# A change to a kernel

A Trainium2 kernel in raw Bass. Each change is traced through the code before it is run; then its result is given, and at the end why.

## The inputs

From the reference program:

~~~python
D_MODEL = 1024
BATCH = 1
SEQ = 512
DEPTH = 2
DEC_BATCH = 8
DEC_SEQ = 4
PAST_LEN = 512
PAGE_SIZE = 128
N_A_LAYERS = DEPTH // 2
N_B_LAYERS = DEPTH - N_A_LAYERS
D_FF = -(-8 * D_MODEL // (3 * 256)) * 256
CHUNK = 128
D_A = 2 * D_MODEL
A_GROUPS = 8
HEAD_DIM = 64
N_HEADS = D_MODEL // HEAD_DIM
N_KV_HEADS = 4
Q_PER_KV = N_HEADS // N_KV_HEADS
ROPE_DIM = HEAD_DIM // 4
ROPE_THETA = 500000.0
CMP_STRIDE = 16
CMP_LEN = 2 * CMP_STRIDE
SEL_BLOCK = 64
SEL_TOPK = 16
WINDOW = 512
Q_BLOCK = 128
N_BRANCH = 3
EPS = 1e-6
ATTN_SCALE = HEAD_DIM ** -0.5
kernel_name = 'yoco_gmlp_nsa_decode_step'
~~~

The reference program's inputs, by name, type and shape:

~~~text
x_prompt: float32 [1, 512, 1024]
x_sample: float32 [8, 4, 1024]
cache_kv_cmp: float32 [40, 128, 2, 4, 64]
cache_kv_slc: float32 [40, 128, 2, 4, 64]
state_kv_win: float32 [8, 512, 2, 4, 64]
page_table: int32 [8, 4]
norm_mix: float32 [2, 1024]
norm_ffn: float32 [2, 1024]
ffn_w_gate: float32 [2, 1024, 2816]
ffn_w_up: float32 [2, 1024, 2816]
ffn_w_down: float32 [2, 2816, 1024]
a_w_in: float32 [1, 1024, 4096]
a_ln_g: float32 [1, 2048]
a_ln_b: float32 [1, 2048]
a_w_spatial: float32 [1, 8, 128, 128]
a_b_spatial: float32 [1, 8, 128]
a_w_out: float32 [1, 2048, 1024]
kv_norm: float32 [1024]
kv_w: float32 [1024, 1536]
k_norm_cmp: float32 [64]
k_norm_slc: float32 [64]
k_norm_win: float32 [64]
cmp_pos_k: float32 [32, 64]
cmp_pos_v: float32 [32, 64]
cmp_w_k: float32 [32, 64, 64]
cmp_w_v: float32 [32, 64, 64]
b_w_in: float32 [1, 1024, 1072]
b_q_norm: float32 [1, 64]
b_w_out: float32 [1, 1024, 1024]
~~~

## The kernel

This version passes the check below. Parts that the changes do not touch are left out, as marked.

~~~python
import numpy as np
from collections import namedtuple
from contextlib import ExitStack
import concourse.bass as bass
from concourse import mybir
F32 = mybir.dt.float32
F32R = mybir.dt.float32r
I32 = mybir.dt.int32
ALU = mybir.AluOpType
ACT = mybir.ActivationFunctionType
AX = mybir.AxisListType
P = 128
# ... lines 13 to 15 left out
TD = NB * TS
# ... lines 17 to 23 left out
NH, NG, R, HD = 16, 4, 4, 64
NBR = 3
PAST, PAGE = 512, 128
# ... lines 27 to 35 left out
QT = TP // P
# ... lines 37 to 48 left out
A_C = A_SG + 2 * TILE_B
# ... lines 50 to 79 left out
    for bp in range(NB // 2):
# ... lines 81 to 114 left out
        self.use = 0
# ... lines 116 to 123 left out
def build_program(nc, x_prompt, x_sample, cache_kv_cmp, cache_kv_slc, state_kv_win, page_table,
# ... lines 125 to 165 left out
    small = at("small", A_C + 1504, [P, 2, 16])
# ... lines 167 to 193 left out
    kvtok = at("kvtok", A_P2, [P, TT, NBR * 512])
# ... lines 195 to 215 left out
    later = [kvtok[0:64, j, 0:512] for j in range(2)]
    ksq, vcr = kvtok[:, 2, 0:248], kvtok[:, 3, 0:248]
    krs = [kvtok[:, 2, 256:504], kvtok[:, 2, 256:504], at("krs2", A_P0 + 32768, [P, 248])]
# ... lines 219 to 222 left out
    kbd = kvtok[:, 3, 256:384].rearrange("p (a n) -> p a n", a=2)
    vcz = at("vcz", A_P0 + 16384, [P, NG, R, HD])
    PTs = [at(f"PTs{j}", a, [P, 2, PAST]) for j, a in enumerate((A_SG, A_P1 + 17408, A_P1 + 29696))]
    PTc = kvtok[:, 0:QT, 0:NG * P]
# ... lines 227 to 230 left out
    PTn = at("PTn", A_P0 + 8704, [TD, 3, P])
# ... lines 232 to 247 left out
    PS = ctx.enter_context(nc.psum_tensor("PS", [P, 8, 512], F32))
# ... lines 249 to 274 left out
    dstep = sem("vector_steps")
# ... lines 276 to 299 left out
    d_s, d_mx, d_ex = sem("sample_scores"), sem("sample_maxima"), sem("sample_exp")
    d_pt, d_ptd, d_pta, d_o, d_oe, d_ot, d_oh = (
# ... lines 302 to 359 left out
    WIDE = PAIRS // 2
    LAST_TILE = 3 * PAIRS // 4
# ... lines 362 to 367 left out
        u, br = v // 2, v % 2
# ... lines 369 to 377 left out
        u, br = v // 2, v % 2
# ... lines 379 to 382 left out
        u, br = v // 2, v % 2
# ... lines 384 to 424 left out
    def _(sp):
# ... lines 426 to 434 left out
        def segment_few(at, w, c0, f0, m0, m1):
            for m in range(m0, m1):
                if m >= 2 or f0:
                    sp.wait_ge(f_mm, f0 + m - 1)
                load_item(m % 2, at[0] + m, *block_of(w, 0, KT, c0 + m * CW))
        def segment(at, w, turns, c0=0, r0=0, kn=KT, w_b=None):
            item = at[0]
            with sp.Fori(0, turns) as i:
                for s in range(2):
                    if w_b is None:
                        c = sp.snap(c0 + (2 * i + s) * CW)
                        src = block_of(w, r0, kn, c)
                    else:
                        c = sp.snap(c0 + i * CW)
# ... lines 449 to 451 left out
        def ffn(l):
            for kind, c in FFN_ORDER:
                if kind == "up":
                    segment(at_ffn[l][kind, c], ffn_w_gate[l], PARTS[c] // 2, c0=FIRST[c] * P, w_b=ffn_w_up[l])
# ... lines 456 to 470 left out
        sp.dma_start(ptab[:, :], page_table.rearrange("(o b) g -> o (b g)", o=1)).then_inc(s_ptab, 16)
        for m in range(4):
            if m < 2:
                sp.wait_ge(f_mm, 7 + m)
            load_item(m % 2, at_mix[0][0] + m, *block_of(a_w_in[0], 0, KT, m * CW))
        for b in range(NB):
            sp.dma_start(kv_win_sample[b, 0:PAST - TS], state_kv_win[b, TS:PAST]).then_inc(s_out, 16)
        segment(at_mix[1], a_w_in[0], 2, c0=D)
        sp.wait_ge(v_fin, 4 * TT)
        sp.dma_start(a_v_sample[0].rearrange("b t d -> (b t) d"), vt[0:TD, QT, :]).then_inc(s_out, 16)
        for c in range(2):
            segment(at_mixd[c], a_w_out[0], 2, r0=c * D)
        sp.wait_ge(up_done, at_mix[1][3] + 8)
        sp.dma_start(late[:, :], c_late).then_inc(s_late, 16)
        for j, g in enumerate((b_q_norm[0], k_norm_slc, k_norm_win)):
            sp.dma_start(hgain[:, j, :], g.rearrange("(o d) -> o d", o=1).to_broadcast([P, HD])).then_inc(s_late, 16)
        for g2 in range(2):
            sp.dma_start(knc[64 * g2:64 * g2 + 64, :], k_norm_cmp.rearrange("(d o) -> d o", o=1)).then_inc(s_late, 16)
        ffn(0)
        segment_few(at_kv, kv_w, 0, 8, 0, 6)
        segment_few(at_q, b_w_in[0], 0, 14, 0, 4)
        sp.wait_ge(halves, 2 * (at_kv[1] + 6))
        sp.dma_start(gw[:, :, :], b_w_in[0][:, D:D + 3 * NH].rearrange("(k p) n -> p k n", p=P)).then_inc(s_gw, 16)
        for j, w in enumerate((cmp_pos_k, cmp_pos_v)):
            for h in range(2):
                for u in range(2):
                    l0 = 16 * h + 8 * u
                    sp.dma_start(posr[8 * h:8 * h + 8, j, 64 * u:64 * u + 64], w[l0:l0 + 8]).then_inc(s_pos, 16)
        sp.wait_ge(k_done, 1)
        for dst, dst_s, br in ((kv_cmp_prompt, kv_cmp_sample, 0), (kv_slc_prompt, kv_slc_sample, 1),
                               (kv_win_prompt, None, 2)):
            sp.dma_start(dst[0].rearrange("(t p) a g d -> p t (a g d)", p=P),
                         kvtok[:, 0:QT, 512 * br:512 * br + 512]).then_inc(s_out, 16)
            if dst_s is not None:
                sp.dma_start(dst_s.rearrange("b t a g d -> (b t) (a g d)"),
                             kvtok[0:TD, QT, 512 * br:512 * br + 512]).then_inc(s_out, 16)
        for b in range(NB):
            sp.dma_start(kv_win_sample[b, PAST - TS:PAST].rearrange("t a g d -> t (a g d)"),
                         kvtok[TS * b:TS * b + TS, QT, 1024:1536]).then_inc(s_out, 16)
        def pages(dst, src, b, sem_):
            for pg in range(PAGES):
                v = sp.value_load(ptab[0:1, b * PAGES + pg:b * PAGES + pg + 1], min_val=0, max_val=NPOOL - 1)
                row = src.rearrange("n s a g d -> (n s) (a g d)")[bass.ds(v * PAGE, PAGE), :]
                sp.dma_start(dst[:, pg, :], row).then_inc(sem_, 16)
        def cmp_cache(b):
            j = b % len(crows)
            if b >= len(crows):
                sp.wait_ge(c_tr, groups_of(3)[b - len(crows)] + 1)
            pages(crows[j], cache_kv_cmp, b, c_load[j])
        sp.wait_ge(s_ptab, 16)
        sp.wait_ge(w_ready, at_wo[0] + 2)
        sp.wait_ge(f_mm, 18)
        for b in range(2):
            cmp_cache(b)
        sp.wait_ge(halves, 2 * (at_q[1] + 4))
        for j, w in enumerate((cmp_w_k, cmp_w_v)):
            for h in range(2):
                for u in range(2):
                    l0 = 16 * h + 8 * u
                    sp.dma_start(W2[64 * u:64 * u + 64, j, :, 64 * h:64 * h + 64],
                                 w[l0:l0 + 8].rearrange("l d e -> d l e")).then_inc(s_w2, 16)
        for b in range(2, NB):
            cmp_cache(b)
        def sample(b):
            j = b % len(slots)
            if b != IN_SPARE:
                pages(slots[j][:, 0], cache_kv_slc, b, kv_load[j])
            sp.dma_start(slots[j][:, 1],
                         state_kv_win[b].rearrange("(g p) a h d -> p g (a h d)", p=PAGE)).then_inc(kv_load[j], 16)
        sp.wait_ge(c_mm, CUNITS)
        for b in range(3):
            sample(b)
        sp.wait_ge(s_out, OUTS)
        sp.wait_ge(q_bd, 8)
        sample(3)
        sp.wait_ge(a_o, 2 * LAST_TILE)
        sample(4)
        sp.wait_ge(a_s, WSTEPS + PAIRS - WIDE)
# ... lines 549 to 558 stand in the diff
                sp.wait_ge(o_first, 1)
            v = b_w_out[0][:, n * CW:n * CW + CW].rearrange("(p g r d) n -> p g d r n", p=2, g=2, r=R)
            for g2 in range(2):
                for p in range(2):
                    sp.dma_start(raw[64 * g2:64 * g2 + 64, n % 2, R * p:R * p + R, :], v[p, g2]).then_inc(loaded[n % 2], 16)
        ffn(1)
        for half in range(2):
            for t in range(QT):
                if half == 0:
                    sp.wait_ge(y_eva, t + 1)
                else:
                    sp.wait_ge(*((y_evd, t // 2 + 1), (y_eva, QT + t // 2 + 1))[t % 2])
                c = slice(512 * half, 512 * half + 512)
                sp.dma_start(y_prompt[0, t * P:(t + 1) * P, c], ytok[:, t, c]).then_inc(s_out, 16)
        sp.wait_ge(y_evd, 3)
        sp.wait_ge(y_eva, QT + 3)
        sp.dma_start(y_sample.rearrange("b t d -> (b t) d"), ytok[0:TD, QT, :]).then_inc(s_out, 16)
        sp.wait_ge(s_out, OUTS + (2 * QT + 1) * 16)
    @block.tensor
    def _(pe):
        def item_a(rs, ps, n, use, X, kn=KT, fresh=None, mid=None):
            xh, xl = X
            def products(mt, k):
                for W, Xp, last in ((wh, xh, False), (wh, xl, False), (wl, xh, True)):
                    for h in range(2):
                        mm = pe.matmul(PS[:, 4 * ps + 2 * mt + h, 0:HALF], W[:, rs, k, mt * P:mt * P + P],
                                       Xp[:, k * T + h * HALF:k * T + h * HALF + HALF],
                                       start=(k == 0 and W is wh and Xp is xh), stop=(k == kn - 1 and last))
                if k == kn - 1:
                    mm.then_inc(halves, 1)
            pe.wait_ge(w_ready, n + 3)
            if fresh is None:
                for mt in range(2):
                    pe.wait_ge(free[ps], 2 * use + mt + 1)
                    for k in range(kn):
                        products(mt, k)
                    if mt == 0 and mid is not None:
                        mid()
            else:
                pe.wait_ge(free[ps], 2 * use + 2)
                for k in range(kn):
                    pe.wait_ge(xn_ready, fresh + k + 1)
                    for mt in range(2):
                        products(mt, k)
                    if mid is not None and k == KT // 2:
                        mid()
        def item_b(rs, ps, n, use, X, kn=KT, fresh=None, mid=None, gated=False, alone=False):
            (xh, xl), few, part, f0, at_, use0, sel = X
            def products(t, k):
                a = k * T + t * P
                for Xp, W in ((xh, wh), (xh, wl), (xl, wh)):
                    mm = pe.matmul(PS[:, 4 * ps + t // 2, t % 2 * CW:t % 2 * CW + CW], Xp[:, a:a + P], W[:, rs, k, :],
                                   start=(k == 0 and W is wh and Xp is xh), stop=(k == KT - 1 and Xp is xl))
                return mm
            def partials(r=rs):
                for k in range(KT):
                    c = 32 * (k % 4)
                    mm = pe.matmul(PS[c:c + 32, 4 * r + 2, 0:CW], few[:, k, :], raw[:, r, k, :],
                                   start=(k < 4), stop=(k >= 4))
                mm.then_inc(f_mm, 1)
            def gather():
                if gated:
                    pe.wait_ge(gate_st, 2)
                pe.wait_ge(f_lo, n - at_ + f0 + 1)
                pe.matmul(PS[0:TD, 4 * ps + 3, 0:CW], sel[:, :], part[0][:, rs, :], start=True, stop=False)
                return pe.matmul(PS[0:TD, 4 * ps + 3, 0:CW], sel[:, :], part[1][:, rs, :], start=False, stop=True)
            pe.wait_ge(w_ready, n + 3)
            if fresh == 0:
                pe.wait_ge(free[ps], 2 * use + 2)
                for t in range(QT):
                    for k in range(KT):
                        if t % 2 == 0:
                            pe.wait_ge((e_split, xn_ready)[t // 2], k + 1)
                        mm = products(t, k)
                    if t == 2:
                        pe.wait_ge(f_ready, 1)
                        partials()
                pe.wait_ge(f_sel, 3)
# ... lines 637 to 666 left out
        def segment(item, at, turns, X, kn=KT, fresh=None, mid=None):
# ... lines 668 to 861 left out
        for br in range(2):
            for p in range(2):
                bank = t_bank(n)
                c0 = 512 * (1 + br) + P * p
                for t in range(QT):
                    tr = pe.transpose(PS[:, bank, t * P:t * P + P], kvtok[:, t, c0:c0 + P], ident)
                tr.then_inc(t_done, 1)
                n += 1
        bank = t_bank(n)
        for br in range(2):
            for p in range(2):
                c0 = 512 * (1 + br) + P * p
                tr = pe.transpose(PS[:, bank, (2 * br + p) * TD:(2 * br + p + 1) * TD], kvtok[0:TD, QT, c0:c0 + P],
# ... lines 875 to 891 left out
        for p in range(2):
            for pg in range(PAGES):
                tr = pe.transpose(PS[:, p, pg * P:pg * P + P], kvtok[:, pg, P * p:P * p + P], ident)
# ... lines 895 to 897 left out
        for bp in range(NB // 2):
# ... lines 899 to 915 left out
        def cmp_turn(y, i):
# ... lines 917 to 923 left out
            for p in range(2):
                for pg in range(PAGES):
                    c0 = 256 * y + P * p
                    rows = kvtok[:, pg, c0:c0 + P] if y < 2 else crows[b % len(crows)][:, pg, 256 * (y % 2) + P * p:256 * (y % 2) + P * p + P]
                    tr = pe.transpose(PS[:, 2 * (m % 2) + p, pg * P:pg * P + P], rows, ident)
# ... lines 929 to 1020 left out
        def turn_probs(v):
# ... lines 1022 to 1024 left out
            for g2 in range(2):
                n = turn_number(v, g2)
                c0 = 0 if u < WIDE else 2 * P * g2 if u < LAST_TILE else P * (2 * br + g2)
# ... lines 1028 to 1031 left out
                for kt in range(qt + 1):
                    tr = pe.transpose(PS[:, 5 + n % 3, c0 + kt * P:c0 + kt * P + P],
# ... lines 1034 to 1036 left out
        def weigh(v):
# ... lines 1038 to 1043 left out
            for kt in range(qt + 1):
                for g2 in range(2):
                    c0 = 512 * (1 + br) + 256 + HD * (2 * p + g2)
                    mm = pe.matmul(PS[64 * g2:64 * g2 + 64, 4, 0:P], kvtok[:, kt, c0:c0 + HD],
# ... lines 1048 to 1056 left out
            if b == IN_SPARE:
                pe.wait_ge(s_spare, 16 * PAGES)
            for br in range(lo, hi):
                C = cached(b, br)
                for p in range(2):
                    if b >= 1:
                        pe.wait_ge((d_kd, d_ka)[p], 2 * (b - 1) + br + 1)
                    for pg in range(PAGES):
                        tr = pe.transpose(PS[:, 2 * br + p, pg * P:pg * P + P], C[:, pg, P * p:P * p + P], ident)
                    tr.then_inc(d_tr, 1)
        pe.wait_ge(t_eva, TQ // 2 + 2 * QT)
        for u in range(PAIRS + 3):
            if u < WIDE:
                scores(2 * u)
                scores(2 * u + 1)
            elif u < PAIRS:
                narrow_scores(u)
            if u == 0:
                cmp_finish(CUNITS - 1)
                block_turn()
            if u == 2:
                pe.wait_ge(z_fill, R)
            w, t = weighed_in(u), turned_in(u)
            if w is not None:
                weigh(2 * w)
                weigh(2 * w + 1)
            if t is not None:
                turn_probs(2 * t)
                turn_probs(2 * t + 1)
            if u == PAIRS:
                pe.wait_ge(a_ex, 4 * (PAIRS - 1))
                d_keys(0, 0, 1)
            if u == PAIRS + 1:
                pe.wait_ge(a_ex, 4 * PAIRS)
                d_keys(0, 1, 2)
        pe.wait_ge(q_bd, 8)
        def d_scores(bp):
            four = [(2 * bp + s, p, slice(64 * s + 32 * p, 64 * s + 32 * p + 32), slice(32 * p, 32 * p + 32))
                    for p in range(2) for s in range(2)]
            if bp >= 1:
                pe.wait_ge(d_ex, 5 * bp)
            if bp == NB // 4:
                pe.wait_ge(n_done, 3)
            for br in range(2):
                pe.wait_ge(d_kd, 4 * bp + br + 3)
                pe.wait_ge(d_ka, 4 * bp + br + 3)
                for b, p, rows, own in four:
                    pe.matmul(PS[rows, 4 + br, :], Qbd[:, 1, p, b, own], KTd[b % 2][:, br, p, :], start=True, stop=True)
                for b, p, rows, own in four:
                    pe.matmul(PS[rows, 6, br * TD:br * TD + TD], Qbd[:, 1, p, b, own], knT[:, br, p, :], start=True, stop=True)
            for b, p, rows, own in four:
                mm = pe.matmul(PS[rows, 6, 2 * TD:2 * TD + NCMP], Qbd[:, 0, p, b, own], kcr[:, 1 + b, p, :],
                               start=True, stop=True)
            mm.then_inc(d_s, 1)
        def d_turn(bp):
            for copied_keys in (d_kd, d_ka):
                pe.wait_ge(copied_keys, min(4 * bp + 8, 2 * NB))
            for br in range(2):
                pe.wait_ge(d_ex, 5 * bp + br + 1)
                for pg in range(PAGES):
                    c0 = br * (PAST + TD) + pg * P
                    tr = pe.transpose(PS[:, br, pg * P:pg * P + P], PD[:, c0:c0 + P], ident)
                tr.then_inc(d_pt, 1)
            pe.wait_ge(d_ex, 5 * bp + 5)
            for br in range(2):
                c0 = br * (PAST + TD) + PAST
                pe.transpose(PS[0:TD, 2, br * P:br * P + P], PD[:, c0:c0 + TD], ident)
            c0 = 2 * (PAST + TD)
            pe.transpose(PS[0:NCMP, 2, 2 * P:3 * P], PD[:, c0:c0 + NCMP], ident).then_inc(d_pt, 1)
        def d_weigh(bp):
            if bp >= 1:
                pe.wait_ge(d_oh, 4 * bp)
            four = [(s, [cached(2 * bp + s, br) for br in range(2)], slice(64 * s + 32 * p, 64 * s + 32 * p + 32), P * p)
                    for p in range(2) for s in range(2)]
            for br in range(2):
                pe.wait_ge(*((d_ptd, 3 * bp + 1), (d_pta, bp + 1))[br])
                for pg in range(PAGES):
# ... lines 1134 to 1145 stand in the diff
            mm.then_inc(d_o, 1)
        def d_back(bp):
            pe.wait_ge(d_oe, bp + 1)
            pe.transpose(PS[:, 7, 3 * P:4 * P], od[:, 0:P], ident).then_inc(d_ot, 1)
        def out_first(mt):
            pe.wait_ge(loaded[0], 64 * (at_wo[0] // 2 + 1))
            pe.wait_ge(free[0], 2 * at_wo[2] + mt + 1)
            for k in range(KT):
                mm = pe.matmul(PS[:, 2 * mt, 0:HALF], raw[:, 0, k, mt * P:mt * P + P], oT[:, k, 0:HALF],
                               start=(k == 0), stop=(k == KT - 1))
            if mt == 1:
                mm.then_inc(o_first, 1)
        def out_rest():
            pe.wait_ge(w_ready, at_wo[0] + 3)
            for k in range(KT):
                pe.wait_ge(o_lo, k + 1)
                for mt in range(2):
                    for W, X, last in ((wh, act2[0], False), (wh, act2[1], False), (wl, act2[0], True)):
                        mm = pe.matmul(PS[:, 2 * mt + 1, 0:HALF], W[:, 0, k, mt * P:mt * P + P], X[:, k * T + HALF:k * T + T],
                                       start=(k == 0 and W is wh and X is act2[0]), stop=(k == KT - 1 and last))
                    if k == KT - 1:
                        mm.then_inc(halves, 1)
        d_keys(1)
        pe.wait_ge(a_oh, PAIRS)
        d_scores(0)
        d_keys(2)
        d_keys(3)
        for bp in range(NB // 2):
            d_turn(bp)
            if bp + 1 < NB // 2:
                d_scores(bp + 1)
            d_weigh(bp)
            if 2 * bp + 4 < NB:
                d_keys(2 * bp + 4)
            if bp == NB // 2 - 1:
                out_first(0)
            d_back(bp)
            if 2 * bp + 4 < NB:
                d_keys(2 * bp + 5)
        out_first(1)
        out_rest()
        pe.wait_ge(o_lo, 2 * KT)
        item_a(1, 1, at_wo[0] + 1, at_wo[2], act2)
        segment(item_a, (at_wo[0] + 2, 0, at_wo[2] + 1), 1, act2)
        ffn(1)
        for t in range(QT):
            pe.wait_ge(y_eva, t + 1)
            if t == 0:
                pe.wait_ge(free[1], 2 * last_use + 3)
            for k in range(4, KT - 1):
                turn_out(t, k)
        pe.wait_ge(free[1], 2 * last_use + 4)
        for t in range(QT):
            turn_out(t, KT - 1).then_inc(y_tr, 1)
        for k in range(KT):
            tr = turn_out(QT, k)
        tr.then_inc(y_tr, 1)
    def turned(n):
        bank = TURN_BANK[n] if n < TK + TQ else 6
        if n < 4:
            return KTb[:, n // 2, n % 2, :], PS[:, bank, :]
        if n == 4:
            return knT[:, :, :, :].rearrange("p b g t -> p (b g t)"), PS[:, bank, 0:4 * TD]
        kind, n = divmod(n - TK, TQ)
        t, p = (n // 2, n % 2) if kind else (n % TT, n // TT)
        m = P if t < QT else TD
        return ((qTn, qTr)[kind][:, R * p:R * p + R, t * P:t * P + m],
                PS[:, bank, :].rearrange("p (r t) -> p r t", r=R)[:, :, 0:m])
    def first(x, k, g):
        return x[:, k * T + 2 * P * g:k * T + (2 * P, T)[g]]
    def x_bank(n):
        t, half = n // 2, n % 2
        m = P if t < QT else TD
        return (hT[:, 4 * half:4 * half + 4, t * P:t * P + m],
                PS[:, 4 + n % 4, :].rearrange("p (k t) -> p k t", k=4)[:, :, 0:m])
    NORM_OUT = [[(0, act0)], [(16, act0)], [(32, act0), (8, act1)], [(24, act0)]]
    NORM_AT = [0, 8, 16, 32]
# ... lines 1223 to 1235 left out
    def _(act):
# ... lines 1237 to 1440 left out
        g, X = NORM_OUT[2][1]
# ... lines 1442 to 1445 left out
        segment_few(at_kv, 3, rows_evac(kvtok, ACT.Copy), part_b, 8, True)
# ... lines 1447 to 1449 left out
        for br in range(2):
            c0 = 512 * (1 + br)
            act.activation(ksqt[:, :, 256 * br:256 * br + 256], kvtok[:, :, c0:c0 + 256], ACT.Square).then_inc(k_sq, 1)
# ... lines 1453 to 1550 left out
            kind, p, g2 = j // 4, j // 2 % 2, j % 2
            q, g = (qTn, qTr)[kind], 2 * p + g2
            dst = Qbd[64 * g2:64 * g2 + 64, kind, p, :, 16 * g:16 * g + 16].rearrange("q b (r t) -> q b r t", r=R)
            src = q[64 * g2:64 * g2 + 64, R * p:R * p + R, TP:T].rearrange("q r (b t) -> q b r t", b=NB)
            act.activation(dst, src, ACT.Copy).then_inc(q_bd, 1)
        def exps(v):
            qt, br = pair(v // 2)[0], v % 2
            W = (qt + 1) * P
            act.wait_ge(a_mx, v + 1)
            if v >= 4:
                act.wait_ge(a_pt, 2 * v - 6)
            for g2 in range(2):
                act.activation(PB[:, v % 4, g2, 0:W], PS[:, 2 * br + g2, 0:W], ACT.Exp, bias=hst[:, v % 4, g2:g2 + 1],
                               scale=-1.0, accum_out=hst[:, v % 4, 4 + g2:5 + g2]).then_inc(a_ex, 1)
        def narrow_exps(u):
            W = (pair(u)[0] + 1) * P
            act.wait_ge(a_mx, WSTEPS + u - WIDE + 1)
            act.wait_ge(a_pt, 2 * (WSTEPS - 4 + u - WIDE) + 2 if u < WIDE + 4 else turn_number(2 * u - 7, 1) + 1)
            for br in range(2):
                for g2 in range(2):
                    j = 2 * g2 + br
                    act.activation(probs_at(2 * u + br, g2)[:, 0:W], PS[:, 2 * (u % 2) + g2, 2 * P * br:2 * P * br + W], ACT.Exp,
                                   bias=hstn[:, u % 2, 0, j:j + 1], scale=-1.0,
                                   accum_out=hstn[:, u % 2, 2, j:j + 1]).then_inc(a_ex, 1)
        def heads_out(u):
            qt, p, r = pair(u)
            act.wait_ge(a_o, 2 * u + 2)
            act.activation(oT[:, R * p + r, qt * P:qt * P + P], PS[:, 4, 0:P], ACT.Copy).then_inc(a_oh, 1)
        def narrow_turned(u):
            act.wait_ge(a_pt, turn_number(2 * u, 0) + 1)
            act.wait_ge(a_o, max(WSTEPS, 2 * u - 4))
            act.activation(PTs[u % 3][:, 0, :], PS[:, 5 + turn_number(2 * u, 0) % 3, :], ACT.Copy).then_inc(a_pta, 1)
        def probs_turned(v):
            u = v // 2
            W = (pair(u)[0] + 1) * P
            act.wait_ge(a_pt, 2 * v + 1)
            if v >= 3:
                act.wait_ge(a_o, v - 2)
            act.activation(PTs[v % 3][:, 0, 0:W], PS[:, 5 + 2 * v % 3, 0:W], ACT.Copy).then_inc(a_pta, 1)
        def d_keys(b, lo=0, hi=2):
            if b == 1:
                act.wait_ge(s_out, OUTS)
            for br in range(lo, hi):
                act.wait_ge(d_tr, 4 * b + 2 * br + 2)
                act.activation(KTd[b % 2][:, br, 1, :], PS[:, 2 * br + 1, :], ACT.Copy).then_inc(d_ka, 1)
        for u in range(PAIRS + 3):
            w, t = weighed_in(u), turned_in(u)
            if u == 0:
                cmp_finish(CUNITS - 1)
            if u < WIDE:
                exps(2 * u)
            if u == 0:
                act.wait_ge(s_out, OUTS)
                for j in range(QT):
                    act.wait_ge(b_pt, j + 1)
                    act.activation(PTc[:, QT - 1 - j, :], PS[:, 4 + j, :], ACT.Copy).then_inc(b_pe, 1)
            if w is not None:
                heads_out(w)
            if t is not None and WIDE <= t < LAST_TILE:
                narrow_turned(t)
            if WIDE <= u < PAIRS:
                narrow_exps(u)
            if t is not None and t < WIDE:
                probs_turned(2 * t)
            if u < WIDE:
                exps(2 * u + 1)
            if t is not None and t < WIDE:
                probs_turned(2 * t + 1)
            if u == 1:
                fill()
                act.wait_ge(z_q, 1)
            if 3 <= u < 7:
                sample_queries(2 * u - 6)
                sample_queries(2 * u - 5)
            if u == PAIRS:
                cmp_finish(CUNITS - 2)
                exp_table()
# ... lines 1628 to 1638 stand in the diff
        d_keys(2)
        d_exps(0)
        d_keys(3)
        for bp in range(NB // 2):
            act.wait_ge(d_pt, 3 * bp + 2)
            act.activation(PTd[:, 4:8, :].rearrange("p k t -> p (k t)"), PS[:, 1, :], ACT.Copy).then_inc(d_pta, 1)
            if bp + 1 < NB // 2:
                d_exps(bp + 1)
            if 2 * bp + 4 < NB:
                d_keys(2 * bp + 4)
            if bp == NB // 2 - 1:
                split(0, at_wo[0], at_wo[0] // 2)
            act.wait_ge(d_ot, bp + 1)
            for p in range(2):
                for g2 in range(2):
                    act.activation(head_out(oT, p, g2, bp), head_psum(p, g2), ACT.Copy).then_inc(d_oh, 1)
            if 2 * bp + 4 < NB:
                d_keys(2 * bp + 5)
        act.wait_ge(d_oh, 4 * (NB // 2))
        for h in (1, 0):
            for k in range(KT):
                a = k * T + h * HALF
                act.activation(act2[0][:, a:a + HALF], oT[:, k, h * HALF:h * HALF + HALF], ACT.Copy).then_inc(o_hi, 1)
        split(1, at_wo[0] + 1, at_wo[0] // 2)
        root_table()
        last_segment(at_wo, 3)
        spread_deviations(2)
        ffn(1)
        for half, pieces in enumerate((range(QT), (1, 3, QT))):
            for t in pieces:
                act.wait_ge(y_tr, QT * half + t + 1)
                act.activation(*y_piece(t, half), ACT.Copy).then_inc(y_eva, 1)
    @block.vector
    def _(dve):
        link = Link(dve, dstep)
        def split(rs, n, kn=KT):
            dve.wait_ge(w_hi, n + 1)
            dve.tensor_tensor(wl[:, rs, 0:kn, :], raw[:, rs, 0:kn, :], wh[:, rs, 0:kn, :].bitcast(F32),
                              ALU.subtract).then_inc(w_ready, 1)
        def segment(at, turns, evac, tail=True, steps=0):
            item, unit, use, up = at
            def body(i, splits):
                for s in range(2):
                    evac(i, s, unit + 2 * i + s, use + i)
                    if splits:
                        split(s, item + 2 * i + s + 2)
            n = turns if tail else turns - 1
            with dve.Fori(0, n) as i:
                link.loop(i, steps)
                body(i, True)
            link.done(n, steps)
            if not tail:
                body(turns - 1, False)
        def partials(part, s, f):
            dve.wait_ge(f_hi, f + 1)
            dve.tensor_tensor(part[1][:, s, :], PS[:, 4 * s + 2, 0:CW], part[0][:, s, :].bitcast(F32),
                              ALU.subtract).then_inc(f_lo, 1)
        def segment_few(at, turns, evac, part, f0, ahead):
            item, unit, use, up = at
            def body(i, last):
                for s in range(2):
                    evac(i, s, unit + 2 * i + s, use + i)
                    if not (last and s == 1):
                        partials(part, 1 - s, f0 + 2 * i + s + 1)
                    split(s, item + 2 * i + s + 2)
            partials(part, 0, f0)
            with dve.Fori(0, turns - 1) as i:
                body(i, False)
            body(turns - 1, not ahead)
        def stats_evac(i, s, unit, use):
            dve.wait_ge(free[s], 2 * use + 4)
            for t in range(TT):
                dve.bn_stats(bstat[:, t, bass.ds(2 * i + s, 1), :], vt[:, t, bass.ds((2 * i + s) * CW, CW)]).then_inc(v_stat, 1)
        def none(i, s, unit, use):
            pass
        def residual(i, s, unit, use):
            for mt in range(2):
# ... lines 1716 to 1719 left out
        def store(X, tile, mt, u=sg):
# ... lines 1721 to 1791 left out
        for j, s in enumerate((free[0], free[0], free[1], free[1], w_ready, w_ready)):
            dve.memset(small[:, 0, j:j + 1], 0.0).then_inc(s, 1)
# ... lines 1794 to 2016 left out
        g, X = NORM_OUT[2][1]
# ... lines 2018 to 2043 left out
        def key(br):
            c0 = 512 * (1 + br)
            return kvtok[:, :, c0:c0 + 256].rearrange("p t (h d) -> p t h d", d=HD)
        def mean_squares(src, cols_):
            r = stats[:, cols_:cols_ + 20]
            link(dve.tensor_reduce(r.rearrange("p (t h) -> p t h", t=TT), src.rearrange("p t (h d) -> p t h d", d=HD),
                                   AX.X, ALU.add))
        dve.wait_ge(s_late, 16 * 6)
        link(dve.tensor_scalar(hgain[:, 0, :], hgain[:, 0, :], -SCALE, None, ALU.mult))
        for br in range(2):
# ... lines 2054 to 2057 left out
        for br in range(2):
            heads(key(br), 20 * br, 1 + br)
        for br in range(2):
# ... lines 2061 to 2068 left out
        dve.memset(small[:, 1, 0:1], 0.0).then_inc(k_done, 1)
# ... lines 2070 to 2075 left out
        for q in range(NG):
# ... lines 2077 to 2091 left out
            if q % 2:
                dve.memset(small[:, 1, 1:2], 0.0).then_inc(k_done, 1)
# ... lines 2094 to 2100 left out
        dve.tensor_reduce(gd[:, :, :], gtmp[:, :, :, :].rearrange("p b h r -> p b r h"), AX.X, ALU.add).then_inc(g_d, 1)
# ... lines 2102 to 2116 left out
        def block_maxima(y):
# ... lines 2118 to 2120 left out
            link(dve.tensor_reduce(top, ecmp[j][:, :, 0:NCMP], AX.X, ALU.min))
            dve.tensor_scalar(top, top, CEILING, None, ALU.min).then_inc(b_mx, 1)
        def block_sums(j):
            f = cstat[:, 1, j, :]
            dve.wait_ge(b_ex, j + 1)
            link(dve.tensor_reduce(f, ecmp[j][:, :, 0:NCMP], AX.X, ALU.add))
# ... lines 2127 to 2178 left out
        def rows(t):
# ... lines 2180 to 2185 left out
        for y in range(CUNITS):
# ... lines 2187 to 2198 left out
            if y < TT:
                if y == 0:
                    dve.wait_ge(t_done, TK + TQ)
                rope_products(rows(y), NH, y, 0)
                link.settle()
                rope_sums(rows(y), NH, y, 0)
                link.settle()
                dve.memset(small[:, 1, 2:3], 0.0).then_inc(k_done, 1)
            cmp_join(y)
        cmp_squares(CUNITS - 2)
        def maxima(v):
            qt, br = pair(v // 2)[0], v % 2
            st = hst[:, v % 4, :]
            S2 = PS[:, 2 * br:2 * br + 2, :]
            d = S2[:, :, qt * P:qt * P + P]
            dve.wait_ge(a_s, v + 1)
            link(dve.tensor_tensor(d, d, late[:, C_CAUS:C_CAUS + P].unsqueeze(1).to_broadcast([P, 2, P]), ALU.add))
            dve.tensor_reduce(st[:, 0:2], S2[:, :, 0:(qt + 1) * P], AX.X, ALU.min).then_inc(a_mx, 1)
        def inverse_sums(v):
            dve.wait_ge(a_ex, 2 * v + 2)
            dve.reciprocal(hst[:, v % 4, 6:8], hst[:, v % 4, 4:6]).then_inc(a_f, 1)
        def probs_turned(v):
            u = v // 2
            W = (pair(u)[0] + 1) * P
            dve.wait_ge(a_pt, 2 * v + 2)
            if v >= 3:
                dve.wait_ge(a_o, v - 2)
            dve.tensor_copy(PTs[v % 3][:, 1, 0:W], PS[:, 5 + (2 * v + 1) % 3, 0:W]).then_inc(a_ptd, 1)
        def narrow_maxima(u):
            qt = pair(u)[0]
            st = hstn[:, u % 2, :, :]
            S4 = PS[:, 2 * (u % 2):2 * (u % 2) + 2, :].rearrange("p g (r w) -> p g r w", r=2)
            d = S4[:, :, :, qt * P:qt * P + P]
            dve.wait_ge(a_s, WSTEPS + u - WIDE + 1)
            link(dve.tensor_tensor(d, d, late[:, C_CAUS:C_CAUS + P].unsqueeze(1).unsqueeze(1).to_broadcast([P, 2, 2, P]), ALU.add))
            dve.tensor_reduce(st[:, 0, :].rearrange("p (g r) -> p g r", g=2), S4[:, :, :, 0:(qt + 1) * P], AX.X,
                              ALU.min).then_inc(a_mx, 1)
        def narrow_sums(u):
            st = hstn[:, u % 2, :, :]
            dve.wait_ge(a_ex, 4 * u + 4)
            dve.reciprocal(st[:, 3, :], st[:, 2, :]).then_inc(a_f, 1)
        def narrow_turned(u):
            n = turn_number(2 * u + 1, 1)
            dve.wait_ge(a_pt, n + 1)
            dve.wait_ge(a_o, max(WSTEPS, 2 * u - 4))
            dve.tensor_copy(PTs[u % 3][:, 1 if u < LAST_TILE else 0, :], PS[:, 5 + n % 3, :]).then_inc(a_ptd, 1)
        def d_keys(b, lo=0, hi=2):
            if b == 1:
                dve.wait_ge(s_out, OUTS)
            for br in range(lo, hi):
                dve.wait_ge(d_tr, 4 * b + 2 * br + 1)
                dve.tensor_copy(KTd[b % 2][:, br, 0, :], PS[:, 2 * br, :]).then_inc(d_kd, 1)
        for u in range(PAIRS + 2):
            t = turned_in(u)
            if 1 <= u <= WIDE:
                inverse_sums(2 * u - 1)
            if u < WIDE:
                maxima(2 * u)
                if u == 0:
                    block_sums(QT - 1)
                maxima(2 * u + 1)
            elif u < PAIRS:
                narrow_maxima(u)
            if WIDE < u <= PAIRS:
                narrow_sums(u - 1)
            if t is not None and t < WIDE:
                probs_turned(2 * t)
            if u < WIDE:
                inverse_sums(2 * u)
            if t is not None and t < WIDE:
                probs_turned(2 * t + 1)
            if t is not None and t >= WIDE:
                narrow_turned(t)
            if u >= PAIRS:
                d_keys(0, u - PAIRS, u - PAIRS + 1)
        W = PAST + TD
        def d_maxima(bp, mid=None):
            dve.wait_ge(d_s, bp + 1)
            w = PS[:, 5, 0:TS]
            link.put(dve.tensor_tensor(w, w, late[:, C_WIN:C_WIN + TS], ALU.add))
            v = PS[:, 6, 0:2 * TD].rearrange("p (b t) -> p b t", b=2)
            link(dve.tensor_tensor(v, v, late[:, C_NEW + bp * TD:C_NEW + (bp + 1) * TD].unsqueeze(1).to_broadcast([P, 2, TD]), ALU.add))
            link.put(dve.tensor_reduce(small[:, 1, 2:4], v, AX.X, ALU.min))
# ... lines 2282 to 2289 stand in the diff
            link(dve.tensor_tensor(f[:, 1:3], small[:, 0, 6:8], small[:, 0, 8:10], ALU.add))
            link.put(dve.reciprocal(f[:, 1:3], f[:, 1:3]))
# ... lines 2292 to 2301 stand in the diff
        d_maxima(0, mid=2)
        d_keys(2, 1, 2)
        d_keys(3)
        for bp in range(NB // 2):
            dve.wait_ge(d_pt, 3 * bp + 1)
            dve.tensor_copy(PTd[:, 0:4, :].rearrange("p k t -> p (k t)"), PS[:, 0, :]).then_inc(d_ptd, 1)
            dve.wait_ge(d_pt, 3 * bp + 3)
            dve.tensor_copy(PTn[:, 0:2, :].rearrange("p k t -> p (k t)"), PS[0:TD, 2, 0:2 * P]).then_inc(d_ptd, 1)
            dve.tensor_copy(PTn[0:NCMP, 2, :], PS[0:NCMP, 2, 2 * P:3 * P]).then_inc(d_ptd, 1)
            d_factors(bp)
            if bp + 1 < NB // 2:
                d_maxima(bp + 1)
            if 2 * bp + 4 < NB:
                d_keys(2 * bp + 4, 0, 1)
            d_combine(bp)
            if 2 * bp + 4 < NB:
                d_keys(2 * bp + 4, 1, 2)
                d_keys(2 * bp + 5)
        split(0, at_wo[0])
        for h in (1, 0):
            for k in range(KT):
                a = k * T + h * HALF
                dve.wait_ge(o_hi, (1 - h) * KT + k + 1)
                dve.tensor_tensor(act2[1][:, a:a + HALF], oT[:, k, h * HALF:h * HALF + HALF],
                                  act2[0][:, a:a + HALF].bitcast(F32), ALU.subtract).then_inc(o_lo, 1)
        split(1, at_wo[0] + 1)
        last_segment(at_wo, 3)
        spread_squares(2)
        ffn(1)
        for t, half in ((0, 1), (2, 1), (QT, 0)):
            dve.wait_ge(y_tr, QT + t + 1)
            dve.tensor_copy(*y_piece(t, half)).then_inc(y_evd, 1)
    @block.gpsimd
    def _(pool):
        pool.memset(vt[:, QT, :], 0.0)
        def few_tokens(few, g):
            pool.tensor_tensor(few[:, :, :], hT[:, :, TP:T], gains[:, g:g + KT].unsqueeze(2).to_broadcast([P, KT, TD]),
                               ALU.mult).then_inc(f_ready, 1)
        pool.wait_ge(xn_ready, KT)
        few_tokens(few_v, 0)
        pool.wait_ge(xn_ready, 3 * KT)
        few_tokens(few_k, 32)
        few_tokens(few_q, 8)
        pool.wait_ge(g_d, 1)
        pool.wait_ge(c_ss, 1)
        for j in range(QT):
            pool.memset(ecmp[j][:, :, :], 0.0).then_inc(z_set, 1)
        pool.wait_ge(n_done, 1)
        pool.memset(kbd, 0.0).then_inc(b_kd, 1)
        pool.wait_ge(b_kd, 1)
        for p in range(2):
            for g2 in range(2):
                rows = slice(64 * g2, 64 * g2 + 64)
                pool.tensor_copy(kbd[rows, p, 32 * g2:32 * g2 + NCMP], kcr[rows, 0, p, :]).then_inc(b_kd, 1)
        def block_step(j, n, ready, op, done):
            e = ecmp[j][:, :, 0:NCMP]
            pool.wait_ge(ready, j + 1)
            pool.tensor_tensor(e, e, cstat[:, n, j, :].unsqueeze(2).to_broadcast([P, NH, NCMP]), op).then_inc(done, 1)
        block_step(0, 0, b_mx, ALU.subtract, b_sh)
        for j in range(QT):
            if j + 1 < QT:
                block_step(j + 1, 0, b_mx, ALU.subtract, b_sh)
            if j == QT - 1:
                pool.wait_ge(t_eva, TQ // 2 + TQ)
                pool.memset(vcz[:, :, :, :], 0.0).then_inc(z_set, 1)
                pool.wait_ge(c_mm, CUNITS)
                pool.memset(Qbd[:, :, :, :, :], 0.0).then_inc(z_q, 1)
            block_step(j, 1, b_f, ALU.mult, b_p)
        for v in range(HALVES):
            u, br = v // 2, v % 2
            qt, p, r = pair(u)
            pool.wait_ge(a_f, v + 1 if u < WIDE else WSTEPS + u - WIDE + 1)
            for g2 in range(2):
                x = probs_at(v, g2)[:, 0:(qt + 1) * P]
                c = 3 * head(p, g2, r) + 1 + br
                f = hst[:, v % 4, 6 + g2:7 + g2] if u < WIDE else hstn[:, u % 2, 3, 2 * g2 + br:2 * g2 + br + 1]
                pool.tensor_scalar(x, x, f, gates[:, qt, c:c + 1], ALU.mult, ALU.mult).then_inc(a_p, 1)
    ctx.close()
# ... lines 2380 to 2403 left out
~~~

## The check

Each version is built for the chip and then run in the instruction-level simulator with its race detector on. The run must end, and the outputs must be finite and agree with the reference within bounds. A version can fail by a data race, a semaphore race, a deadlock, NaN or inf, wrong values, a read of memory that it has not written, or a refusal by the build. The simulator fills memory that was never written with NaN and refuses most reads of bytes that still belong to an earlier tile.

## Change 1, to the kernel above

~~~diff
--- before.py
+++ after.py
@@ -549,10 +549,10 @@
         sample(5)
         sp.wait_ge(a_o, HALVES)
         pages(spare, cache_kv_slc, IN_SPARE, s_spare)
-        sp.wait_ge(d_o, 1)
+        sp.wait_ge(d_o, 3)
         for b in range(6, NB):
             sample(b)
-        sp.wait_ge(d_o, 2)
+        sp.wait_ge(d_o, 6)
         for n in range(4):
             sp.wait_ge(w_ready, at_wo[0] + n + 1)
             if n == 2:
@@ -1134,12 +1134,13 @@
                     for s, C, rows, e in four:
                         pe.matmul(PS[rows, 7, br * P:br * P + P], PTd[:, 4 * br + pg, rows], C[br][:, pg, 256 + e:256 + e + P],
                                   start=(br == 0 and pg == 0), stop=False)
-            pe.wait_ge(d_ptd, 3 * bp + 3)
-            for br in range(2):
+                if br == 0:
+                    pe.wait_ge(d_ptd, 3 * bp + 3)
                 c0 = 512 * (1 + br) + 256
                 for s, C, rows, e in four:
-                    pe.matmul(PS[rows, 7, br * P:br * P + P], PTn[:, br, rows], kvtok[0:TD, QT, c0 + e:c0 + e + P],
-                              start=False, stop=False)
+                    mm = pe.matmul(PS[rows, 7, br * P:br * P + P], PTn[:, br, rows], kvtok[0:TD, QT, c0 + e:c0 + e + P],
+                                   start=False, stop=False)
+                mm.then_inc(d_o, 1)
             for s, C, rows, e in four:
                 mm = pe.matmul(PS[rows, 7, 2 * P:3 * P], PTn[0:NCMP, 2, rows], vc[:, 1 + 2 * bp + s, e:e + P],
                                start=False, stop=True)
@@ -1628,11 +1629,12 @@
             if u >= PAIRS and u < PAIRS + 2:
                 d_keys(0, u - PAIRS, u - PAIRS + 1)
         def d_exps(bp):
-            act.wait_ge(d_mx, bp + 1)
             W = PAST + TD
             for j, (c0, n, src, row) in enumerate(((0, PAST, PS[:, 4, :], 1), (W, PAST, PS[:, 5, :], 2),
                                                    (PAST, TD, PS[:, 6, 0:TD], 1), (W + PAST, TD, PS[:, 6, TD:2 * TD], 2),
                                                    (2 * W, NCMP, PS[:, 6, 2 * TD:2 * TD + NCMP], 0))):
+                if j < 2:
+                    act.wait_ge(d_mx, 2 * bp + j + 1)
                 act.activation(PD[:, c0:c0 + n], src, ACT.Exp, bias=small[:, 0, row:row + 1], scale=-1.0,
                                accum_out=small[:, 0, 6 + j:7 + j]).then_inc(d_ex, 1)
         d_keys(1)
@@ -2282,8 +2284,10 @@
             link.put(dve.tensor_reduce(small[:, 0, 0:1], PS[:, 6, 2 * TD:2 * TD + NCMP], AX.X, ALU.min))
             if mid is not None:
                 d_keys(mid, 0, 1)
-            link(dve.tensor_reduce(small[:, 1, 0:2], PS[:, 4:6, :], AX.X, ALU.min))
-            dve.tensor_tensor(small[:, 0, 1:3], small[:, 1, 0:2], small[:, 1, 2:4], ALU.min).then_inc(d_mx, 1)
+            for br in range(2):
+                link(dve.tensor_reduce(small[:, 1, br:br + 1], PS[:, 4 + br, :], AX.X, ALU.min))
+                dve.tensor_tensor(small[:, 0, 1 + br:2 + br], small[:, 1, br:br + 1], small[:, 1, 2 + br:3 + br],
+                                  ALU.min).then_inc(d_mx, 1)
         def d_factors(bp):
             dve.wait_ge(d_ex, 5 * bp + 5)
             f = small[:, 1, 4:7]
@@ -2292,10 +2296,12 @@
             link(dve.reciprocal(f[:, 0:1], small[:, 0, 10:11]))
             link(dve.tensor_tensor(f, f, gd[:, bp, :], ALU.mult))
         def d_combine(bp):
-            dve.wait_ge(d_o, bp + 1)
             o = od[:, 0:P]
+            dve.wait_ge(d_o, 3 * bp + 1)
             link(dve.tensor_scalar(o, PS[:, 7, 0:P], small[:, 1, 5:6], None, ALU.mult))
+            dve.wait_ge(d_o, 3 * bp + 2)
             link(dve.scalar_tensor_tensor(o, PS[:, 7, P:2 * P], small[:, 1, 6:7], o, ALU.mult, ALU.add))
+            dve.wait_ge(d_o, 3 * bp + 3)
             dve.scalar_tensor_tensor(o, PS[:, 7, 2 * P:3 * P], small[:, 1, 4:5], o, ALU.mult, ALU.add).then_inc(d_oe, 1)
         cmp_norm(CUNITS - 2)
         d_keys(1)
~~~

### Trace

1. The diff, hunk by hunk.
- Hunk 1 (sync): the wait before `sample(6)`, `sample(7)` goes from `d_o` 1 to 3; the wait before the `b_w_out` loads into `raw` goes from 2 to 6.
- Hunk 2 (tensor, `d_weigh`): the `PTn`/`kvtok` matmuls move inside the `br` loop. `d_ptd >= 3*bp+3` is waited only at `br == 0`. A new `mm.then_inc(d_o, 1)` follows each `br`. The output is PSUM bank 7, columns `br*P` to `br*P+P`.
- Hunk 3 (scalar, `d_exps`): one `d_mx` wait becomes two, `2*bp+j+1` for `j < 2`. It reads banks 4, 5, 6 and `small[:, 0, 0:3]`, and writes `PD` and `small[:, 0, 6:11]`.
- Hunk 4 (vector, `d_maxima`): the reduce over `PS[:, 4:6, :]` splits per `br`; `d_mx` is incremented twice per pair.
- Hunk 5 (vector, `d_combine`): three waits on `d_o` (`3*bp+1`, `+2`, `+3`), one before each read of bank 7.

2. Counts of `d_o`. `NB = 8`, so `bp` runs 0 to 3. Each `d_weigh` now increments three times: after `br` 0, after `br` 1, after the `vc` matmuls. Values at the end of each pair are 3, 6, 9, 12. The old 1 and 2 meant the end of `d_weigh(0)` and `d_weigh(1)`; the new 3 and 6 mean the same points. All increments are attached to matmuls. The Trainium skill, page TensorE: Matmul & The Clock Gate, states that matmuls start and end in program order, so each value names one point of the tensor stream. Hunk 1 keeps its meaning, and the highest wait, `3*3+3 = 12`, is reached.

3. Accumulation in bank 7. `four` covers rows 0:32, 64:96, 32:64, 96:128, one quadrant each. `start` is true only at `br == 0 and pg == 0`, which clears the written bits of the bank in each of the four quadrants. New order per quadrant: columns 0:128 take four page matmuls, then the `PTn[:, 0]` matmul adds; columns 128:256 find clear bits at the first page of `br` 1, overwrite, then add; columns 256:384 are overwritten by the `vc` matmul. No second start falls between them. The sums equal the old ones.

4. Inputs of the moved matmuls. `d_ptd` gets three increments per pair on the vector queue: `PTd[:, 0:4]`, `PTn[:, 0:2]`, `PTn[0:NCMP, 2]`. The wait `3*bp+3` at `br == 0` comes before the first `PTn` read and holds for the later ones on the same queue. `PTd[:, 4:8]` is still covered by `d_pta >= bp+1` at the top of `br` 1. Could the earlier `d_ptd` wait block? The third copy needs only `d_pt >= 3*bp+3`, produced by `d_turn(bp)`, which is issued before `d_weigh(bp)`. No cycle arises.

5. Counts of `d_mx`. Two increments per pair give 2, 4, 6, 8. Scalar waits: `bp` 0 takes 1 and 2, `bp` 3 takes 7 and 8. Steps `j` = 2, 3, 4 follow the wait at `j` = 1 on the same queue. They read `small[:, 0, 1]`, `small[:, 0, 2]`, `small[:, 0, 0]` and bank 6. The last is written by a `link.put` reduce ahead of the first `link(...)` in the loop; the body of `Link` is left out, and the usage matches the old order of put, link, increment.

6. Does the earlier Exp collide with the vector engine? At `j` = 0 the scalar engine reads bank 4 after `d_mx = 2*bp+1`. The bank 4 reduce is linked before the `tensor_tensor` that increments, so it is finished. The vector engine then reads bank 5 and writes `small[:, 1, 1]` and `small[:, 0, 2]`; the scalar engine reads `small[:, 0, 1]` and writes `small[:, 0, 6]`. Banks and bytes differ. At `j` = 1 bank 5 is read after the second increment, which follows the linked bank 5 reduce. `small[:, 0, 6]` is read by `d_factors(bp-1)` through linked instructions that precede `d_maxima(bp)`. This hunk pair closes on `act.wait_ge(d_mx, 2 * bp + j + 1)`.

7. Does `d_combine` read bank 7 while the tensor engine still writes it? Take `bp` = 0. The line `dve.wait_ge(d_o, 3 * bp + 1)` passes when the last `PTn[:, 0]` matmul ends. The next vector instruction is `dve.tensor_scalar(o, PS[:, 7, 0:P], ...)`, over all 128 partitions of bank 7. After that increment the tensor queue issues 16 page matmuls and 4 `PTn` matmuls into `PS[rows, 7, P:2P]`, then 4 into `PS[rows, 7, 2P:3P]`. Their only wait is `d_pta >= bp+1`, which the scalar engine increments after `d_pt >= 3*bp+2`; it says nothing about the vector read. No vector increment lies between the read and those matmuls: `d_oe` comes only on the third instruction, and the tensor engine waits on it in `d_back`, after `d_weigh`.

8. Could another wait delay the vector engine past the end of `d_weigh`? Before `d_combine(bp)` the vector queue runs `d_factors(bp)`, `d_maxima(bp+1)` and `d_keys(2*bp+4, 0, 1)`. For `bp` = 0, `d_keys(4, 0, 1)` waits `d_tr >= 17`. The tensor queue issues `d_keys(4)` after `d_weigh(0)`; keys 0 to 3 give 16 increments, so 17 comes from a transpose behind all of `d_weigh(0)`. For `bp` = 0 the read is therefore ordered after the writes, and step 7 is corrected for that trip. For `bp` = 1, `d_keys(6, 0, 1)` waits `d_tr >= 25`, again behind `d_weigh(1)`, so that trip is covered too.

9. For `bp` = 2, `2*2+4 = 8` is not below `NB`, so no `d_keys` precedes `d_combine(2)`. The last wait on another engine's work before it is `d_s >= 4` in `d_maxima(3)`, from `d_scores(3)`, issued before `d_weigh(2)`. Then `d_o >= 7` admits the read of columns 0:128 while the `br` 1 matmuls are unordered with it, and `d_o >= 8` admits the read of columns 128:256 beside the `vc` matmuls into 256:384. For `bp` = 3 there is neither `d_maxima` nor `d_keys`; `d_o >= 10` and `>= 11` leave the same gaps, and the vector engine is likely already waiting, so the overlap is direct.

10. Do disjoint columns make this safe? The Trainium skill, page PSUM — Partial Sum Buffer, states that a tensor write and a vector read on one bank and quadrant at once raise a collision error even at different columns, and that guards go by bank and quadrant. The read spans all four quadrants and the matmuls write all four. The old single wait stood after the last matmul and gave that guard; the new first two waits do not.

11. Remaining places. The third read waits `3*bp+3`, after all matmuls. `d_back` writes `PS[:, 7, 3P:4P]` after `d_oe`, unchanged. `d_weigh(bp+1)` still waits `d_oh >= 4*(bp+1)`. No operand changes engine or memory, and no space is added.

12. Weighing. Counts, accumulation and the `d_mx` split hold, and no deadlock appears. The fault found is the unordered pair in bank 7: vector reads at `d_o` 7 and 8 (then 10 and 11) against tensor writes to other columns of the same bank and quadrants. The missing order is present on every schedule. The forecast is a data race, a PSUM bank conflict, met first in `d_combine(2)`.

Verdict before the run: it fails with a data race (chance of passing: 14 in 100).

### Result

The version failed with a data race.

~~~text
PsumBankConflict: PSUM bank conflict (core 0): DVE READ(PS) and the earlier PE WRITE(PS) both use PSUM bank 7, partitions 0-31, and nothing orders them: the earlier instruction is PE instruction #8214 and engine DVE is only synchronized with PE instructions through #8201.
Prior Instruction I-10010 :  PE Matmult out=[dt.float32@PS_set+3712:[[4096, 32], [1, 128]]] in=[dt.float32@cache4_165_set+3840:[[4096, 128], [1, 128]], dt.float32@PTd_157_set+896:[[1024, 128], [1, 32]]] start_tensor_calc=False stop_tensor_calc=False tile_size=(128, 32) tile_position=(0, 0) 
Current Instruction I-17913 : DVE TensorScalarPtr wait:S[sample_out]>=7 out=[dt.float32@od_159_set:[[256, 128], [1, 128]]] in=[dt.float32@PS_set+3584:[[4096, 128], [1, 128]], dt.float32@small_86_set+21:[[32, 128], [1, 1]]] op0=AluOpType.mult reverse0=False op1=AluOpType.bypass reverse1=False apply_transpose=False is_tensor_scalar_addr=False is_scalar_tensor_tensor=False is_tensor_tensor_scan=False negate_second_output=False  update:S[vector_steps]++1
~~~

## Trying a fix

Step 9 found this fault: S[sample_out]>=7 is `3 * bp + 1` at `bp` 2, reading PS at 3584, while PE #8214, past #8201, writes the `br` 1 page at 3712. The first read must wait for the last bank 7 matmul, at every `bp`.

~~~diff
--- before.py
+++ after.py
@@ -2298,9 +2298,7 @@
         def d_combine(bp):
             o = od[:, 0:P]
-            dve.wait_ge(d_o, 3 * bp + 1)
+            dve.wait_ge(d_o, 3 * bp + 3)
             link(dve.tensor_scalar(o, PS[:, 7, 0:P], small[:, 1, 5:6], None, ALU.mult))
-            dve.wait_ge(d_o, 3 * bp + 2)
             link(dve.scalar_tensor_tensor(o, PS[:, 7, P:2 * P], small[:, 1, 6:7], o, ALU.mult, ALU.add))
-            dve.wait_ge(d_o, 3 * bp + 3)
             dve.scalar_tensor_tensor(o, PS[:, 7, 2 * P:3 * P], small[:, 1, 4:5], o, ALU.mult, ALU.add).then_inc(d_oe, 1)
         cmp_norm(CUNITS - 2)
~~~

The count `3 * bp + 3` comes from the last `vc` matmul, so all three vector reads follow every bank 7 write of `d_weigh(bp)`; `d_back` still waits for `d_oe`. The values 3, 6, 9 and 12 are all reached, and no tensor work before them needs `d_combine(bp)`, so no deadlock arises. The split `d_mx` keeps banks 4 and 5 apart. The remaining risk is a hidden fault in that split, since the body of `Link` is left out. Chance of passing: 93 in 100.

The patched version passed the check.

The run confirms that `3 * bp + 3` before the first bank 7 read cures the fault in the simulator; the patched version was not run on a chip. The order is needed at every `bp`, but step 8 shows that other waits already gave it for pairs 0 and 1, so the raised count adds it only for pairs 2 and 3. The patch gives up the overlap of those reads with later matmuls, and no wait now stands at the values of the two earlier `d_o` increments, `3 * bp + 1` and `3 * bp + 2`.

## Why change 1 failed

The deciding rule stands in the Trainium skill, page PSUM — Partial Sum Buffer: two engines must be ordered by bank and quadrant, whatever the columns. Before the change, one increment on the last `vc` matmul and `dve.wait_ge(d_o, bp + 1)` ahead of all three reads gave that order. A chip would be harmed too: by that page such an overlap raises a collision error and mostly gives the reader wrong data.

The trace in hindsight. Step 9 decided it, with the rule of step 10. Step 7 is false in "No vector increment lies between the read and those matmuls": the read itself increments `vector_steps` by 1, though no printed tensor wait uses it. Step 7's choice of `bp` = 0 was corrected in step 8. Step 5 is false as worded in "The last is written by a `link.put` reduce": the last item of its list is bank 6, which the `d_scores` matmuls and the linked `tensor_tensor` on `v` write, while that reduce reads bank 6 and writes `small[:, 0, 0:1]`. Steps 5 and 6 rested on the left-out body of `Link`, step 8 on partly left-out lines of the tensor `d_keys`. The patched version keeps the `d_mx` split and the moved matmuls, and its pass bears out steps 3 to 6 on these for the simulator only. The gaps at 8, 10 and 11 were not reported and are absent there.

To carry over. When a semaphore increment moves earlier so that another engine reads part of a PSUM bank, check on every trip, the last ones included, that no later matmul, nor any access by a third engine, touches the same bank and quadrant unordered with that read. Disjoint columns give no protection.
